# A change to a kernel

A Trainium2 kernel in Tile. Each change is traced through the code before it is run; then its result is given, and at the end why.

## The inputs

From the reference program:

~~~python
D_MODEL = 1024
BATCH = 1
SEQ = 256
DEPTH = 1
GRID_W = 64
CTX_LEN = 256
EPS = 1e-6
N_MOD = 6
D_HY = 512
HY_ORDER = 2
HY_BANDS = 16
HY_EMB = 1 + 2 * HY_BANDS
HY_FFN = 64
HY_DECAY_TARGET = 1e-2
HY_FAST_PCT = 0.3
HY_SLOW_PCT = 1.5
NA_HEADS = 8
HEAD_DIM = 64
D_NA = NA_HEADS * HEAD_DIM
WIN_ROWS = 8
WIN_COLS = 16
ROPE_THETA = 10000.0
NEG_INF = -1e30
PEER_HEADS = 8
PEER_N_KEYS = 128
PEER_N_EXPERTS = PEER_N_KEYS * PEER_N_KEYS
PEER_TOPK = 16
PEER_D_KEY = 256
PEER_D_HALF = PEER_D_KEY // 2
PEER_BLOCK = 128
COL_HY = 0
COL_Q = COL_HY + 3 * D_HY
COL_K = COL_Q + D_NA
COL_V = COL_K + D_NA
COL_G_HY = COL_V + D_NA
COL_G_NA = COL_G_HY + D_MODEL
N_PROJ = COL_G_NA + D_MODEL
DEPTH_2 = 2
N_HEADS = 8
HEAD_DIM_2 = 128
N_KV_HEADS = 2
Q_PER_KV = N_HEADS // N_KV_HEADS
ATTN_WIDTH = N_HEADS * HEAD_DIM_2
KV_WIDTH = N_KV_HEADS * HEAD_DIM_2
IDX_HEADS = 8
IDX_DIM = 64
TOPK_MAX = 256
Q_BLOCK = 128
ROPE_THETA_2 = 500000.0
ROPE_FRACTION = 4
SSD_EXPAND = 2
SSD_HEAD_DIM = 64
def setup_inputs(seed=0):
    out = dict(first_inputs(seed))
    for name, value in second_inputs(seed + 1).items():
        if name != "x":
            out[name + "_2"] = value
    return out
def setup_inputs(seed=0):
    import zlib
    import numpy as np
    out = dict(_drawn_inputs(seed))
    spreads = {}
    factors = {'q_norm_g': 5.428,
     'k_norm_g': 4.98,
     'na_rpb': 13.408,
     'ssd_conv_b_2': 4.934,
     'ssd_norm_w_2': 3.517,
     'ffn_conv_b_2': 5.364,
     'norm_final_w_2': 8.05,
     'hy_sin_freq': 3.373,
     'norm_ffn_w_2': 4.513}
    for name, (base, spread) in spreads.items():
        noise = np.random.default_rng([zlib.crc32(name.encode()), seed]).standard_normal(out[name].shape)
        drawn = base * np.exp(spread * noise) if base else spread * noise
        out[name] = jnp.asarray(drawn.astype(out[name].dtype))
    for name, factor in factors.items():
        out[name] = (out[name] * factor).astype(out[name].dtype)
    return out
~~~

## The kernel

This version passes the check below. Parts that the changes do not touch are left out, as marked.

~~~python
from contextlib import ExitStack
import numpy as np
import concourse.bass as bass
from concourse import mybir
F32 = mybir.dt.float32
F32R = mybir.dt.float32r
F16 = mybir.dt.float16
F8 = mybir.dt.float8e4
U32 = mybir.dt.uint32
I32 = mybir.dt.int32
AF = mybir.ActivationFunctionType
ALU = mybir.AluOpType
AX = mybir.AxisListType
PSUM = bass.MemoryType.PSUM
D = 1024
T = 256
KB = 8
EPS = 1e-6
NEG = -1e30
LOW = -3e38
N_ACT = 88
RING = 88
PACE = 1.4
CHUNKS = ((0, 32), (32, 88), (88, 128))
FFN = 2816
MIX = []
# ... lines 27 to 29 left out
NF = FFN // 128
def _units(w):
    k, n = w.shape
    return np.ascontiguousarray(
        w.reshape(k // 128, 128, n // 128, 128).transpose(2, 1, 0, 3)
    ).reshape(n // 128, 128, k)
def _units_wide(w):
    k, n = w.shape
    return np.ascontiguousarray(
        w.reshape(2, k // 256, 128, n // 256, 256).transpose(3, 0, 2, 1, 4)
    ).reshape(n // 128, 128, k)
def _col(v):
    return v.reshape(-1, 128).T
# ... lines 43 to 114 left out
def _pack_consts(names):
    c = _consts()
    off, cols, n = {}, [], 0
    for k in names:
        a = c[k]
        off[k] = (n, a.shape[1])
        n += a.shape[1]
        cols.append(a)
    return np.ascontiguousarray(np.concatenate(cols, 1)), off
C0 = ["ident", "ones", "one1", "feats"]
C1 = ["na_cos", "na_sin", "na_perm", "idft", "blk"]
CD = ["decay", "dft"]
# ... lines 127 to 129 left out
def _pack(i):
# ... lines 131 to 144 left out
    def rows(v):
        o = np.zeros((128, v.shape[1]), np.float32)
        o[: v.shape[0]] = v
        return o
    small = np.stack([i["hy_f1_b"][0], i["hy_f2_b"][0], i["hy_f3_b"][0], i["hy_sin_freq"][0]], 1)
    vec = [
# ... lines 151 to 156 left out
        ("qg", np.tile(i["q_norm_g"][0], 2)[:, None]),
        ("kg", np.tile(i["k_norm_g"][0], 2)[:, None]),
# ... lines 159 to 166 left out
    f["bv"] = np.ascontiguousarray(np.tile(b[None, V0:G0], (128, 1)))
# ... lines 168 to 176 left out
    def half(wt):
        k, n = wt.shape
        return np.ascontiguousarray(
            wt.reshape(4, 128, n // 256, 2, 128).transpose(2, 1, 3, 0, 4)
        ).reshape(n // 256, 128, 1024)
# ... lines 182 to 190 left out
    for l in range(2):
# ... lines 192 to 202 left out
        vec = [
# ... lines 204 to 211 left out
            ("dtb", np.tile(i["ssd_dt_bias_2"][l][None, :], (128, 1))),
            ("alog", np.tile(i["ssd_a_log_2"][l][None, :], (128, 1))),
            ("dsk", np.tile(i["ssd_d_2"][l][None, :], (128, 1))),
# ... lines 215 to 227 left out
def _offsets(widths):
    o, n = {}, 0
    for k, w in widths:
        o[k] = n
        n += w
    return o, n
# ... lines 234 to 237 left out
class Stream:
    def __init__(self, b, raw_bufs, hl_bufs, ahead):
        self.b = b
        self.units = []
        self.n_dma = 0
        self.n_split = 0
        self.pos = 0
        self.raw = {}
        self.hl = {}
        self.R = raw_bufs
        self.H = hl_bufs
        self.ahead = ahead
        self.side = {}
    def add(self, ap, split=True, lo="v"):
        self.units.append((ap, split, lo))
    def dma_to(self, n):
        nc = self.b.nc
        while self.n_dma < min(n, len(self.units)):
            ap = self.units[self.n_dma][0]
            w = ap.shape[1]
            t = self.b.wp.tile([128, 1024], F32, tag="wraw", name="wraw", bufs=self.R)
            self.b.tc.keep_in_program_order(nc.sync.dma_start(t[:, :w], ap))
            self.raw[self.n_dma] = t
            for f in self.side.pop(self.n_dma, ()):
                f()
            self.n_dma += 1
    def split_to(self, n):
        nc = self.b.nc
        while self.n_split < min(n, len(self.units)):
# ... lines 267 to 274 left out
            hi = self.b.wp.tile([128, 1024], F32R, tag="whi", name="whi", bufs=self.H)
            lo = self.b.wp.tile([128, 1024], F32R, tag="wlo", name="wlo", bufs=self.H)
# ... lines 277 to 279 left out
            self.hl[j] = (hi, lo)
    def next(self, width=128):
        j = self.pos
        self.pos += 1
        ap, split, _ = self.units[j]
        f = ap.shape[1]
        self.split_to(j + 1)
        self.dma_to(j + self.R)
        self.split_to(j + self.ahead)
        if not split:
            return self.raw.pop(j)[:, :f].rearrange("p (k n) -> p k n", n=width)
        hi, lo = self.hl.pop(j)
        return tuple(a[:, :f].rearrange("p (k n) -> p k n", n=width) for a in (hi, lo))
class Bg:
    def __init__(self):
        self.q = []
        self.purse = 0.0
        self.rotate = False
    def add(self, gen):
        self.q.append(gen)
    def step(self, n=1):
        for _ in range(n):
            for g in list(self.q):
                try:
                    next(g)
                except StopIteration:
                    self.q.remove(g)
    def spend(self, us):
        self.purse = min(self.purse + us, us) if self.purse > 0 else self.purse + us
        while self.purse > 0 and self.q:
            try:
                c = next(self.q[0])
            except StopIteration:
                self.q.pop(0)
                continue
            if c is None:
                break
            self.purse -= c
            if self.rotate:
                self.q.append(self.q.pop(0))
    def drain(self):
        while self.q:
            self.step()
def _run(gen):
    for _ in gen:
        pass
class Builder:
    def __init__(self, tc, I, out, dbg=None):
        self.tc = tc
        self.nc = tc.nc
        self.I = I
        self.out = out
        self.dbg = dbg or (lambda name, ap: None)
        self.bg = Bg()
        self.manual = False
    def mm(self, out, lhsT, rhs, start=True, stop=True):
        self.nc.tensor.matmul(out, lhsT, rhs, start=start, stop=stop)
    def mm3(self, out, w, x, kbs, first=True, last=True, ks=None):
        whi, wlo = w
        xhi, xlo = x
        seq = [(whi, xhi), (whi, xlo), (wlo, xhi)]
        n = 0
        for a, c in seq:
            for k in range(kbs):
                kx = k if ks is None else ks + k
                self.mm(out, a[:, k, :], c[:, kx, :], start=first and n == 0, stop=last and n == 3 * kbs - 1)
                n += 1
    def mm3t(self, out, ws, x, tsl):
        xhi, xlo = x
        n, k0, kn = 0, 0, sum(w[0].shape[1] for w in ws)
        for whi, wlo in ws:
            kbs = whi.shape[1]
            for a, c in ((whi, xhi), (whi, xlo), (wlo, xhi)):
                for k in range(kbs):
                    self.mm(out, c[:, k0 + k, tsl], a[:, k, :], start=n == 0, stop=n == 3 * kn - 1)
                    n += 1
            k0 += kbs
    def split(self, hi, lo, src, hi_eng="s"):
        nc = self.nc
        if hi_eng == "s":
            nc.scalar.activation(hi, src, AF.Copy)
        else:
            nc.vector.tensor_copy(hi, src)
        nc.vector.tensor_tensor(lo, src, hi.bitcast(F32), op=ALU.subtract)
    def shifted(self, hi, lo, tmp, x, mul, r, sh):
        nc = self.nc
        nc.vector.scalar_tensor_tensor(tmp, x, mul, r, op0=ALU.mult, op1=ALU.mult)
        nc.scalar.activation(hi, tmp, AF.Identity, bias=sh)
        nc.vector.scalar_tensor_tensor(lo, tmp, sh, hi.bitcast(F32), op0=ALU.add, op1=ALU.subtract)
    def rstd(self, ps, sq, r, x3):
        nc = self.nc
        for k in range(0, KB, 2):
            nc.scalar.activation(sq[:, k:k + 2, :], x3[:, k:k + 2, :], AF.Square)
        for k in range(KB):
            self.mm(ps, self.c0("ones"), sq[:, k, :], start=k == 0, stop=k == KB - 1)
        nc.vector.tensor_scalar_add(r, ps, EPS)
        nc.scalar.activation(r, r, AF.Sqrt)
        nc.vector.reciprocal(r, r)
    def c0(self, key):
        o = {"ident": 0, "ones": 128, "one1": 256, "feats": 384}[key]
        w = 256 if key == "feats" else 128
        return self.c0t[:, o:o + w]
    def build(self, stages=("first", "peer", "l0", "l1"), x_in=None, final=True):
        nc, tc, I = self.nc, self.tc, self.I
        with ExitStack() as ctx:
            if self.manual:
                ctx.enter_context(tc.manual_schedule())
            self.wp = ctx.enter_context(tc.tile_pool(name="wp", bufs=1))
            self.gp = ctx.enter_context(tc.tile_pool(name="gp", bufs=1))
            self.st = Stream(self, 5, 3, 3)
            self.dram = ctx.enter_context(tc.tile_pool(name="dram", bufs=1, space=bass.MemoryType.DRAM))
            self.c0t = self.gp.tile([128, 640], F32, name="c0t")
            self.ident = self.c0t[:, 0:128]
            self.xT = self.gp.tile([128, KB, T], F32, name="xT", tag="xs")
            self.mod = self.gp.tile([128, 48, 2], F32, name="mod")
            self.vec1 = self.gp.tile([128, V1N], F32, name="vec1")
            self.add_units(stages)
            if "first" in stages:
                self.first_block()
            else:
                nc.gpsimd.dma_start(self.c0t, I["c0"])
                nc.gpsimd.dma_start(self.vec1, I["vec1"])
                nc.gpsimd.dma_start(self.xT, I["x_in"].rearrange("p (k t) -> p k t", t=T))
                if "peer" in stages:
                    nc.gpsimd.dma_start(self.mod, I["mod_in"].rearrange("p (k t) -> p k t", t=2))
            if "peer" in stages:
                self.peer()
            with tc.tile_pool(name="c3", bufs=1) as cp:
                self.cp = cp
                c3t = cp.tile([128, 1920], F32, name="c3t")
                nc.gpsimd.dma_start(c3t, I["c3"])
                self.c3 = {}
                o = 0
                for k, w in (("a_cos", 256), ("a_sin", 256), ("a_perm", 128), ("i_cos", 256), ("i_sin", 256),
                             ("i_perm", 128), ("upper", 128), ("negmask", 512)):
                    self.c3[k] = c3t[:, o:o + w]
                    o += w
                self.identr = cp.tile([32, 32], F32R, name="identr")
                nc.vector.tensor_copy(self.identr, self.ident[0:32, 0:32])
                self.zp = cp.tile([128, 4, T + 4], F32, name="zp")
                nc.vector.memset(self.zp[:, :, 0:4], 0.0)
                for l in range(2):
                    if f"l{l}" in stages:
                        self.vec2 = cp.tile([128, V2N], F32, name="vec2", tag="vec2")
                        nc.gpsimd.dma_start(self.vec2, I[f"vec2{l}"])
                        self.mixer(l)
                        self.ffn(l)
                if final:
                    self.final()
            if not final:
                nc.sync.dma_start(self.out.rearrange("(k p) t -> p k t", p=128), self.xT)
    def add_units(self, stages):
        I, st = self.I, self.st
        if "first" in stages:
# ... lines 434 to 440 left out
            for n, u in enumerate(main):
                st.add(u)
                if n >= 4 and late:
                    st.add(I["w_ada"][late.pop(0)], split=False)
            assert not late
            for n in range(4):
# ... lines 447 to 451 left out
        if "peer" in stages:
# ... lines 453 to 456 left out
            for s in self.peer_order():
                st.add(I["pu"][s[1]] if s[0] == "u" else I["pv"][s[1]])
        for l in range(2):
            if f"l{l}" not in stages:
# ... lines 461 to 465 left out
            for kind, n in MIX:
                st.add(I[f"wn{l}"][n] if kind == "v" else w[n])
            for n in range(2, 18):
                st.add(I[f"wn{l}"][n])
            for n in range(39, 55):
                st.add(w[n])
            for n in range(8):
                st.add(I[f"wpa{l}"][n])
            for n in range(8):
                for h in range(2):
# ... lines 476 to 485 left out
    def peer_order(self):
        seq, u = [], N_ACT
        for v in range(128):
            while u < 128 and u < min(RING + v, N_ACT + (3 * v + 3) // 2):
                seq.append(("u", u))
                u += 1
            seq.append(("v", v))
        return seq
    def first_block(self):
        nc, tc, I, st, bg = self.nc, self.tc, self.I, self.st, self.bg
        v1 = lambda k, j=0: self.vec1[:, V1[k] + j:V1[k] + j + 1]
        with ExitStack() as ctx:
            ap_ = ctx.enter_context(tc.tile_pool(name="fa", bufs=1))
            ps = ctx.enter_context(tc.tile_pool(name="fps", bufs=1, space=PSUM))
            hxh = ap_.tile([128, KB, 2 * T], F32R, name="hxh", tag="hxh")
            hxl = ap_.tile([128, KB, 2 * T], F32R, name="hxl", tag="hxl")
            kall = self.xT.rearrange("p k t -> p (k t)").rearrange("p (a t) -> p a t", t=2 * T)
            kf = ap_.tile([128, 2, 2, 2, 512], F32, name="kf")
            c1t = ap_.tile([128, 1666], F32, name="c1t")
            dftt = ap_.tile([128, 1024], F32, name="dftt")
            bvt = ap_.tile([128, 512], F32, name="bvt")
# ... lines 507 to 511 left out
            cr = ap_.tile([128, D], F32, name="cr")
            self.junk = ap_.tile([128, D], F32, name="junk")
            bqk = ap_.tile([128, 8], F32, name="bqk")
            self.ada = []
            hz = ap_.tile([128, 12, T], F32, name="hz")
            dp = ctx.enter_context(tc.tile_pool(name="fd", bufs=1))
            def pacc(n=T):
                return ps.tile([128, n], F32, tag="acc", name="acc", bufs=2)
            cs = dp.tile([128, KB, 2], F32, name="cs")
            cr1 = dp.tile([128, D], F32, name="cr1", tag="yn")
            self.cr = (cr, cr1)
            xc = dp.tile([128, KB, 2 * T], F32, name="xc", tag="gates")
            f4 = dp.tile([64, 2048], F32, name="f4", tag="yh")
            dect = dp.tile([128, 1024], F32, name="dect", tag="on")
# ... lines 526 to 539 left out
            for j in range(2):
                for half in range(2):
                    a = ps.tile([128, 512], F32, tag=("acc", "hy")[j], name="crb", bufs=2)
# ... lines 543 to 546 left out
            sc = ps.tile([128, 8, 2], F32, tag="sc", name="ada", bufs=2)
            rst = [None, None]
            def rms(half):
                sq = dp.tile([128, KB, T], F32, tag="vn", name="sq")
                rst[half] = dp.tile([128, T], F32, tag="rpb", name=f"rstd{half}", bufs=2)
                self.rstd(ps.tile([128, T], F32, tag="aux", name="nrm", bufs=2), sq, rst[half],
                          xc[:, :, half * T:(half + 1) * T])
# ... lines 554 to 564 left out
            mul = dp.tile([128, KB, 2], F32, name="mul")
# ... lines 566 to 569 left out
            def modulate(half):
                sl = slice(half * T, (half + 1) * T)
                for k in range(KB):
                    self.shifted(hxh[:, k, sl], hxl[:, k, sl], xc[:, k, sl], xc[:, k, sl], mul[:, k, half:half + 1],
                                 rst[half], self.mod[:, k, half:half + 1])
                    yield
            def second():
                rms(1)
                yield
                yield from modulate(1)
# ... lines 580 to 594 left out
            qr = dp.tile([128, 4, T], F32, name="qr")
            vn = dp.tile([128, 4, 512], F32, name="vn", tag="vn")
            gates = dp.tile([128, 16, T], F32, name="gates", tag="gates")
            yh = dp.tile([128, 2, 4, T], F32R, name="yh", tag="yh")
            ms = dp.tile([128, 24, 2], F32, name="ms")
# ... lines 600 to 636 left out
            mh = ap_.tile([128, KB, T], F32R, name="mh", tag="hxh")
            ml = ap_.tile([128, KB, T], F32R, name="ml", tag="hxl")
# ... lines 639 to 658 left out
    def nxt(self, width=128):
        w = self.st.next(width)
        if self.ada and not self.st.units[self.st.pos][1]:
            self.ada_row(self.ada.pop(0), 1)
        return w
    def ada_row(self, n, cols):
        w = self.st.next(D)[:, 0, :]
        for j in range(cols):
            self.nc.vector.tensor_tensor_reduce(
                out=self.junk, in0=w, in1=self.cr[j], scale=1.0,
                scalar=self.vec1[:, V1["bada"] + n:V1["bada"] + n + 1], op0=ALU.mult, op1=ALU.add,
                accum_out=self.mod[:, n, j:j + 1])
    def filters(self, dp, ps, c1, f4, kf, v1):
# ... lines 672 to 674 left out
        for layer, (name, kk) in enumerate((("f1", 33), ("f2", 64), ("f3", 64))):
            a = ps.tile([64, T], F32, tag="aux", name="fm", bufs=2)
            self.mm(a, self.vec1[:kk, V1[name]:V1[name] + 64], cur)
            z = dp.tile([64, T], F32, tag="rt", name="fz", bufs=2)
            r = dp.tile([64, T], F32, tag="rt", name="fr", bufs=2)
# ... lines 680 to 686 left out
            h = dp.tile([64, T], F32, tag="fh", name="fh", bufs=2)
# ... lines 688 to 693 left out
        for o in range(2):
            hd = dp.tile([128, 2, 2, 512], F32, name="hd", tag="yf")
            nrm = ps.tile([128, 512], F32, tag="sc", name="nrm", bufs=2)
            for tt in range(2):
                for d in range(2):
                    a = ps.tile([128, 512], F32, tag="hy", name="hy", bufs=2)
# ... lines 700 to 702 left out
                    ab = dp.tile([128, 512], F32, tag="s", name="ab", bufs=2)
# ... lines 704 to 706 left out
            rn = dp.tile([128, 512], F32, name="rn", tag="cm")
            nc.vector.reciprocal(rn, nrm)
            nc.vector.memset(hd[0:1, 1, 0, :], 0.0)
            sm = dp.tile([128, 2, 512], F32, tag="yn", name="sm")
# ... lines 711 to 713 left out
            for r, src in ((0, sm), (1, hd[:, 1])):
                for ft in range(2):
                    a = ps.tile([128, 512], F32, tag="hy", name="hy", bufs=2)
# ... lines 717 to 721 left out
    def hy_conv(self, dp, a, n, hz, v1):
        nc = self.nc
        z = dp.tile([128, T + 2], F32, tag="hyz", name="hyz", bufs=2)
        nc.vector.memset(z[:, 0:1], 0.0)
        nc.vector.memset(z[:, T + 1:T + 2], 0.0)
        nc.scalar.activation(z[:, 1:T + 1], a, AF.Identity, bias=v1("bin", n))
        nc.scalar.activation(hz[:, n, :], z[:, 1:T + 1], AF.Identity, scale=v1("cw", 12 + n), bias=v1("cb", n))
        nc.vector.scalar_tensor_tensor(hz[:, n, :], z[:, 0:T], v1("cw", n), hz[:, n, :], op0=ALU.mult, op1=ALU.add)
        nc.vector.scalar_tensor_tensor(hz[:, n, :], z[:, 2:T + 2], v1("cw", 24 + n), hz[:, n, :], op0=ALU.mult, op1=ALU.add)
    def hyena(self, dp, ps, c1, hz, kf, yhh, yhl, v1):
# ... lines 732 to 734 left out
        for o in range(2):
            yn = dp.tile([128, 2, 512], F32, tag="yn", name="yn")
            for tt in range(2):
                a = ps.tile([128, 512], F32, tag="hy", name="hy", bufs=2)
# ... lines 739 to 742 left out
            yf = dp.tile([128, 2, 2, 512], F32, tag="yf", name="yf")
            for ft in range(2):
                pr = []
                for r in range(2):
                    a = ps.tile([128, 512], F32, tag="hy", name="hy", bufs=2)
# ... lines 748 to 751 left out
                t1 = dp.tile([128, 512], F32, tag="cm", name="cm")
# ... lines 753 to 760 left out
            for c in range(4):
                a = ps.tile([128, T], F32, tag="hy", name="hy", bufs=2)
# ... lines 763 to 774 left out
    def qk_evac(self, dp, ps, c1, a, dst, ms, bias, gain, gbias):
        nc = self.nc
        n = dst.shape[-1]
        sq = dp.tile([128, 512], F32, tag="s", name="qsq", bufs=2)
        nc.scalar.activation(dst, a, AF.Identity, scale=gain, bias=gbias)
        nc.scalar.activation(sq[:, :n], a, AF.Square, bias=bias)
        m = ps.tile([128, n // 128, 2], F32, tag="sc", name="ms", bufs=2)
# ... lines 782 to 785 left out
        r = ps.tile([128, T], F32, tag="aux", name="rot", bufs=2)
        self.mm(r, c1["na_perm"], w)
        t1 = dp.tile([128, T], F32, tag="rt", name="rt", bufs=2)
# ... lines 789 to 791 left out
    def qk_norm(self, dp, ps, kall, qr, ms):
# ... lines 793 to 797 left out
        for n in range(4):
            for dst, j0, nt in ((qr[:, n, :], 16 + n * 2, 2), (kall[:, n, :], n * 4, 4)):
                rb = dp.tile([128, 512], F32, tag="s", name="rb", bufs=2)
# ... lines 801 to 803 left out
                a = ps.tile([128, nt * 128], F32, tag="aux", name="rb", bufs=2)
# ... lines 805 to 808 left out
    def na_attn(self, dp, ps, qr, kall, vn, ny):
        nc, I = self.nc, self.I
        on = dp.tile([128, 2, 512], F32, name="on", tag="on")
        for hp in range(4):
            for qt in range(2):
                sc = []
                bts = []
                for e in range(2):
                    bt = dp.tile([128, T], F32, tag="rpb", name="rpb", bufs=2)
                    nc.gpsimd.dma_start(bt, I["rpb"][(hp * 2 + e) * 2 + qt])
                    p = slice(e * 64, e * 64 + 64)
                    a = ps.tile([128, 512], F32, tag="sc", name="sc", bufs=2)
# ... lines 821 to 825 left out
                for e in range(2):
                    a = sc[e]
                    s = dp.tile([128, 512], F32, tag="s", name="s", bufs=2)
                    mx = dp.tile([128, 5], F32, tag="mx", name="mx", bufs=4)
# ... lines 830 to 839 left out
                for e in range(2):
                    s, mx = pr[e]
                    h = hp * 2 + e
                    tp = ps.tile([128, 512], F32, tag="hy", name="tp", bufs=2)
                    for k in range(4):
                        nc.tensor.transpose(tp[:, k * 128:(k + 1) * 128], s[:, k * 128:(k + 1) * 128], self.ident)
                    pt = dp.tile([128, 512], F32, tag="pt", name="pt", bufs=2)
                    nc.scalar.activation(pt, tp, AF.Copy)
                    yield
                    oa = ps.tile([128, 64], F32, tag="aux", name="oa", bufs=2)
# ... lines 850 to 854 left out
        nyt = dp.tile([128, 2, 4, T], F32R, name="nyt", tag="vn")
        ny[0] = (nyt[:, 0], nyt[:, 1])
        nyh, nyl = ny[0]
        for c in range(4):
            tp = ps.tile([128, T], F32, tag="hy", name="tp", bufs=2)
# ... lines 860 to 863 left out
    def peer(self):
        nc, tc, I, st, bg = self.nc, self.tc, self.I, self.st, self.bg
        with ExitStack() as ctx:
            pp = ctx.enter_context(tc.tile_pool(name="pp", bufs=1))
            arena = pp.tile([128, RING, T], F32, name="arena")
            hh = pp.tile([128, KB, T], F32R, name="hh")
            hl = pp.tile([128, KB, T], F32R, name="hl")
            c2t = pp.tile([128, 144], F32, name="c2t")
            io16 = pp.tile([128, 128], F16, name="io16")
            ioq = pp.tile([128, 32, 8, 4], F16, name="ioq")
# ... lines 874 to 878 left out
            spill = self.dram.tile([128, KB, T], F32, name="spill")
            nc.gpsimd.dma_start(spill, xT)
            h = (hh, hl)
            eq = pp.tile([128, 3, T, 4], F16, name="eq")
            jT = pp.tile([128, T], F16, name="jT")
            r = pp.tile([128, T], F32, name="rstd")
            pb = ctx.enter_context(tc.tile_pool(name="ppb", bufs=1, space=PSUM))
            def up(i):
                a = pb.tile([128, T], F32, tag="acc", name="acc", bufs=2)
                self.mm3(a, st.next(), h, KB)
                nc.scalar.activation(arena[:, i % RING, :], a, AF.Gelu)
            def weights(a0, a1):
# ... lines 891 to 893 left out
                for t0 in range(0, T, 8):
                    o1 = pp.tile([128, 14, 32], F16, name="o1", tag="o1")[:, :m, :]
                    o = pp.tile([128, 2, 14, 32], F16, name="oh", tag="oh", bufs=2)[:, :, :m, :]
# ... lines 897 to 902 left out
                    a = pb.tile([128, 8, n], F32, tag="G", name="G", bufs=2)
# ... lines 904 to 912 left out
            def chunk(c):
                while nu[0] < CHUNKS[c][1]:
                    yield
                yield from weights(*CHUNKS[c])
                done[0] = c + 1
            with tc.tile_pool(name="pps", bufs=1, space=PSUM) as ps:
                sq = arena[:, 0:KB, :]
                hn = arena[:, KB:2 * KB, :]
                self.rstd(ps.tile([128, T], F32, tag="aux", name="nrm", bufs=2), sq, r, xT)
                mul = pp.tile([128, KB], F32, name="mul")
# ... lines 923 to 927 left out
                keys = self.gp.tile([128, 16, 128], F32, name="keys", tag="xs")
                nc.gpsimd.dma_start(keys, I["keys"].rearrange("p (a n) -> p a n", n=128))
                tk = Tables(self, pp, c2t)
                def scores(j, qs):
                    a = ps.tile([128, 2, 128], F32, tag="sc", name="sc", bufs=2)
                    for tt in range(2):
                        self.mm(a[:, tt, :], qs[:, tt * 128:(tt + 1) * 128], keys[:, j, :])
                    s = arena[:, 64 + j, :]
                    nc.scalar.activation(s, a.rearrange("p a n -> p (a n)"), AF.Copy)
                    bg.add(tk.choose(j, s))
                def prepare():
                    yield from tk.topk()
                    self.dbg("sel", tk.sel)
                    for q in range(4):
                        a = ps.tile([128, T], F32, tag="aux", name="aux", bufs=2)
# ... lines 943 to 949 left out
                    ohj = pp.tile([128, T, 128], F8, name="ohj", tag="ohj")
# ... lines 951 to 959 left out
                for j in range(16):
                    a = pb.tile([128, T], F32, tag="acc", name="acc", bufs=2)
# ... lines 962 to 978 left out
            with tc.tile_pool(name="pps2", bufs=1, space=PSUM) as ps:
                out = [ps.tile([128, 2, T], F32, name=f"po{n}") for n in range(4)]
                wt = self.gp.tile([128, KB, T], F32R, name="wt", tag="xs")
                order = self.peer_order()
                nsp = 0
                def wsplit(m):
                    self.split(wt[:, m % 4, :], wt[:, 4 + m % 4, :], arena[:, m % RING, :])
# ... lines 986 to 1006 left out
                self.xT = self.gp.tile([128, KB, T], F32, name="xT2", tag="xs")
# ... lines 1008 to 1013 left out
    def v2(self, k, j=0):
        return self.vec2[:, V2[k] + j:V2[k] + j + 1]
    def normed(self, pool, ps, hh, hl, wkey, scratch):
        nc = self.nc
        r = pool.tile([128, T], F32, tag="rst", name="rst")
        self.rstd(ps.tile([128, T], F32, tag="aux", name="nrm"), scratch, r, self.xT)
        for k in range(KB):
            hn = scratch[:, k, :]
            nc.vector.scalar_tensor_tensor(hn, self.xT[:, k, :], self.v2(wkey, k), r, op0=ALU.mult, op1=ALU.mult)
            self.split(hh[:, k, :], hl[:, k, :], hn)
    def causal_conv(self, pool, a, slot, taps, w, nb, wkey, bkey, n, tag):
        nc = self.nc
        z = self.zp[:, slot, :]
        nc.scalar.activation(z[:, 4:], a, AF.Copy)
        c = pool.tile([128, T], F32, tag=tag, name=tag, bufs=2)
        nc.scalar.activation(c, a, AF.Identity, scale=self.v2(wkey, (taps - 1) * nb + n), bias=self.v2(bkey, n))
        for j in range(taps - 1):
            s0 = 4 - (taps - 1) + j
            nc.vector.scalar_tensor_tensor(c, z[:, s0:s0 + T], self.v2(wkey, j * nb + n), c, op0=ALU.mult, op1=ALU.add)
        return c
    def mixer(self, l):
        nc, tc, I, st, bg, c3 = self.nc, self.tc, self.I, self.st, self.bg, self.c3
        with ExitStack() as ctx:
            mp = ctx.enter_context(tc.tile_pool(name=f"mx{l}", bufs=1))
            ps = ctx.enter_context(tc.tile_pool(name=f"mps{l}", bufs=1, space=PSUM))
            hh = mp.tile([128, KB, T], F32R, name="hh", tag="hh")
            hl = mp.tile([128, KB, T], F32R, name="hl", tag="hl")
            zs = mp.tile([128, 2, 2048], F32, name="zs")
            self.normed(mp, ps, hh, hl, "nm", zs[:, 0, :].rearrange("p (k t) -> p k t", t=T))
            h = (hh, hl)
            qT = mp.tile([128, 8, T], F32, name="qT", tag="qT")
            kT = mp.tile([128, 2, T], F32, name="kT")
            qi = mp.tile([128, 5, T], F32, name="qi", tag="qi")
            vn = mp.tile([128, 2, 256], F32, name="vn")
            dtw = mp.tile([128, 2, 40], F32, name="dtw")
            aT = [mp.tile([128, 8, T], F32R, name=f"aT{j}") for j in range(2)]
            bc = mp.tile([128, 8, T], F32, name="bc", tag="bc")
            xs = [mp.tile([128, 2, 512], F32, name=f"xs{g}", tag=f"xs{g}") for g in range(4)]
            xd = [None] * 4
            def acc(n=T):
                return ps.tile([128, n], F32, tag="acc", name="acc", bufs=2)
            def rope(t2, cos, sin, perm, rows):
                n = t2.shape[1]
                a = ps.tile([128, n, T], F32, tag="aux", name="rot")[:rows]
                for j in range(n):
                    self.mm(a[:, j, :], perm[:rows, :rows], t2[:rows, j, :])
                rt = mp.tile([128, 2, T], F32, tag="rt", name="rt")[:rows, :n]
                bcst = lambda x: x[:rows, None, :].to_broadcast([rows, n, T])
                nc.vector.tensor_tensor(rt, bcst(sin), a, op=ALU.mult)
                nc.vector.tensor_tensor(t2[:rows], t2[:rows], bcst(cos), op=ALU.mult)
                nc.vector.tensor_tensor(t2[:rows], t2[:rows], rt, op=ALU.add)
            late = []
            def flush(keep=0):
                while len(late) > keep:
                    late.pop(0)()
            ra = (c3["a_cos"], c3["a_sin"], c3["a_perm"], 32)
            ri = (c3["i_cos"], c3["i_sin"], c3["i_perm"], 128)
            for n in range(5):
                a = acc()
                self.mm3(a, st.next(), h, KB)
                flush()
                nc.scalar.activation(qi[:, n, :], a, AF.Copy)
                if n in (1, 3):
                    late.append(lambda n=n: rope(qi[:, n - 1:n + 1, :], *ri))
                elif n == 4:
                    late.append(lambda: rope(qi[:, 4:5, :], *ri))
            w = st.next(40)
            a = ps.tile([128, 2, 40], F32, tag="acc", name="acc", bufs=2)
# ... lines 1082 to 1092 left out
            for kind, n in MIX:
# ... lines 1094 to 1105 left out
                if kind == "q":
                    dst = qT[:, n, :] if n < 8 else kT[:, n - 8, :]
                    nc.scalar.activation(dst, a, AF.Copy)
                    if n % 2:
                        late.append(lambda n=n: rope(qT[:, n - 1:n + 1, :] if n < 8 else kT, *ra))
                    bg.spend(1.3)
                    continue
# ... lines 1113 to 1115 left out
                th = mp.tile([128, T], F32, tag="th", name="th", bufs=2)
                nc.scalar.activation(th, c, AF.Tanh, scale=0.5)
                if n >= 16:
                    nc.vector.scalar_tensor_tensor(bc[:, n - 16, :], th, 1.0, c, op0=ALU.add, op1=ALU.mult)
                else:
                    xst = mp.tile([128, T], F32, tag="xst", name="xst", bufs=2)
                    nc.vector.scalar_tensor_tensor(xst, th, 1.0, c, op0=ALU.add, op1=ALU.mult)
                    def tr(xst=xst, n=n):
                        tp = ps.tile([128, 2, 128], F32, tag="tp", name="tp")
                        for tt in range(2):
                            nc.tensor.transpose(tp[:, tt, :], xst[:, tt * 128:(tt + 1) * 128], self.ident)
                        nc.scalar.activation(xs[n // 4][:, :, (n % 4) * 128:(n % 4 + 1) * 128], tp, AF.Copy)
                    late.append(tr)
                bg.spend(0.2)
            flush()
            self.dbg(f"qT{l}", qT)
            self.dbg(f"bc{l}", bc)
            bg.drain()
            yT = [None] * 4
            self.zready = 0
            bg.add(self.dsa(mp, ps, l, qT, kT, masks, vn, aT))
            bg.add(self.ssd(mp, ps, l, sd, bc, xs, xd, zs, yT))
            for g in range(4):
                for u in range(2):
                    ws = [st.next(256), st.next(256)]
                    for tt in range(2):
                        a = acc()
                        self.mm3t(a, ws, h, slice(tt * 128, tt * 128 + 128))
                        zsl = zs[:, tt, g * 512 + u * 256:g * 512 + u * 256 + 256]
                        nc.scalar.activation(zsl, a, AF.Tanh, scale=0.5)
                        nc.vector.scalar_tensor_tensor(zsl, zsl, 1.0, a, op0=ALU.add, op1=ALU.mult)
                        if u == 1 and tt == 1:
                            self.zready = g + 1
                        bg.spend(1.1)
            while not self.adone:
                bg.spend(1.0)
            ga = mp.tile([128, 8, T], F32, name="ga")
            gs = mp.tile([128, 8, T], F32, name="gs", tag="qT")
            for n in range(16):
                a = acc()
                self.mm3(a, st.next(), h, KB)
                nc.scalar.activation((ga if n < 8 else gs)[:, n % 8, :], a, AF.Tanh, scale=0.5)
                bg.spend(1.4)
            for n in range(8):
                a = acc()
                self.mm3(a, st.next(), aT, KB)
                nc.vector.scalar_tensor_tensor(ga[:, n, :], ga[:, n, :], 1.0, a, op0=ALU.add, op1=ALU.mult)
                bg.spend(1.1)
            bg.drain()
            bg.rotate = False
            mh = mp.tile([128, KB, T], F32R, name="mh", tag="hh")
            ml = mp.tile([128, KB, T], F32R, name="ml", tag="hl")
            for n in range(8):
                a = acc()
                for half in range(2):
                    w = st.next()
                    i = 0
                    for p, q in ((0, 0), (0, 1), (1, 0)):
                        for k in range(8):
                            kk = half * 8 + k
                            self.mm(a, w[p][:, k, :], yT[kk // 4][q][:, kk % 4, :], start=half == 0 and i == 0,
                                    stop=half == 1 and i == 23)
                            i += 1
                nc.vector.scalar_tensor_tensor(gs[:, n, :], gs[:, n, :], 1.0, a, op0=ALU.add, op1=ALU.mult)
                nc.vector.tensor_tensor(gs[:, n, :], gs[:, n, :], ga[:, n, :], op=ALU.add)
                self.split(mh[:, n, :], ml[:, n, :], gs[:, n, :])
            for n in range(8):
                a = acc()
                self.mm3(a, st.next(), (mh, ml), KB)
                nc.vector.scalar_tensor_tensor(
                    self.xT[:, n, :], a, 0.5, self.xT[:, n, :], op0=ALU.mult, op1=ALU.add)
            self.dbg(f"xm{l}", self.xT)
    def dsa_index(self, mp, ps, qi, dtw, masks):
        nc, c3 = self.nc, self.c3
        neg = c3["negmask"].rearrange("p (a t) -> p a t", a=2)
        for qt in range(2):
            kr = 128 * (qt + 1)
            qs = slice(qt * 128, qt * 128 + 128)
            sc = mp.tile([128, T], F32, name=f"sc{qt}")[:, :kr]
            masks.append(sc)
            for hp in range(4):
                a = [ps.tile([128, T], F32, tag="bg", name="ix", bufs=2)[:, :kr] for _ in range(2)]
# ... lines 1198 to 1200 left out
                rl = mp.tile([128, 2, T], F32, tag="rt", name="rl")
                for e in range(2):
                    nc.scalar.activation(rl[:, e, :kr], a[e], AF.Relu)
                for e in range(2):
                    hd = hp * 2 + e
                    nc.vector.scalar_tensor_tensor(
                        sc, rl[:, e, :kr], dtw[:, qt, 32 + hd:33 + hd], neg[:, qt, :kr] if hd == 0 else sc,
                        op0=ALU.mult, op1=ALU.add)
                yield 0.4
            m8 = mp.tile([128, 8], F32, tag="m8", name="m8", bufs=2)
# ... lines 1211 to 1217 left out
    def dsa(self, mp, ps, l, qT, kT, masks, vn, aT):
        nc = self.nc
        B = lambda shape, name: ps.tile(shape, F32, tag="bg", name=name, bufs=2)
        self.adone = False
        for hd in range(8):
            for qt in range(2):
                kr = 128 * (qt + 1)
                qs = slice(qt * 128, qt * 128 + 128)
                a = B([128, T], "lg")[:, :kr]
                self.mm(a, qT[:, hd, qs], kT[:, hd // 4, :kr])
                p = mp.tile([128, T], F32, tag="pp", name="pp", bufs=2)[:, :kr]
                mx = mp.tile([128, 2], F32, tag="mx", name="mx", bufs=2)
                nc.vector.tensor_tensor_reduce(out=p, in0=a, in1=masks[qt], scale=float(128 ** -0.5), scalar=LOW,
                                               op0=ALU.add, op1=ALU.max, accum_out=mx[:, 0:1])
                nc.vector.tensor_scalar_mul(mx[:, 0:1], mx[:, 0:1], -1.0)
                nc.scalar.activation(p, p, AF.Exp, bias=mx[:, 0:1], accum_out=mx[:, 1:2])
                nc.vector.reciprocal(mx[:, 1:2], mx[:, 1:2])
                nc.vector.tensor_scalar_mul(p, p, mx[:, 1:2])
                yield 0.4
                tp = B([128, 2, 128], "tpp")
                for k in range(qt + 1):
                    nc.tensor.transpose(tp[:, k, :], p[:, k * 128:(k + 1) * 128], self.ident)
                pt = mp.tile([128, 2, 128], F32, tag="pt", name="pt", bufs=2)
                nc.scalar.activation(pt[:, :qt + 1], tp[:, :qt + 1], AF.Copy)
                yield 0.1
                o = B([128, 128], "pv")
                for k in range(qt + 1):
                    self.mm(o, vn[:, k, (hd // 4) * 128:(hd // 4 + 1) * 128], pt[:, k, :], start=k == 0, stop=k == qt)
                self.split(aT[0][:, hd, qs], aT[1][:, hd, qs], o)
                yield 0.1
        self.adone = True
        self.dbg(f"aT{l}", aT[0])
    def softplus(self, mp, x):
        nc = self.nc
        e, s, q = (mp.tile([128, 64], F32, name=f"sp{j}", tag=f"sp{j}") for j in range(3))
# ... lines 1253 to 1268 left out
    def ssd_decay(self, mp, ps, dtw, sd):
        nc, c3 = self.nc, self.c3
        B = lambda shape, name: ps.tile(shape, F32, tag="bg", name=name, bufs=2)
        vrow = lambda k: self.vec2[:, V2[k]:V2[k] + 32]
        b2 = lambda x: x[:, None, :].to_broadcast([128, 2, 32])
        dt = sd["dt"] = mp.tile([128, 2, 32], F32, name="dt")
        na = sd["na"] = mp.tile([128, 32], F32, name="na")
        nb = sd["nb"] = mp.tile([128, 3, 32], F32, name="nb")
        adt = mp.tile([128, 2, 32], F32, name="adt")
        csh = sd["csh"] = mp.tile([32, T], F32R, name="csh")
        csl = sd["csl"] = mp.tile([32, T], F32R, name="csl")
        nc.vector.tensor_tensor(dt, dtw[:, :, 0:32], b2(vrow("dtb")), op=ALU.add)
        yield 0.2
        for _ in self.softplus(mp, dt.rearrange("p a h -> p (a h)")):
# ... lines 1283 to 1292 left out
        csf = mp.tile([32, T], F32, name="csf")
# ... lines 1294 to 1303 left out
    def ssd(self, mp, ps, l, sd, bc, xs, xd, zs, yT):
        nc, c3 = self.nc, self.c3
        B = lambda shape, name: ps.tile(shape, F32, tag="bg", name=name, bufs=2)
        dt, na, nb, csh, csl = (sd[k] for k in ("dt", "na", "nb", "csh", "csl"))
        up = c3["upper"]
        cb = mp.tile([128, 4, 384], F32, name="cb")
# ... lines 1310 to 1318 left out
        xa = mp.tile([128, 2, 2, 512], F32, name="xa", tag="bc")
        for g in range(4):
            xd[g] = xa[:, g] if g < 2 else mp.tile([128, 2, 512], F32, name=f"xd{g}", tag=f"xd{g}")
# ... lines 1322 to 1327 left out
        for g in range(4):
            yp = [ps.tile([128, 512], F32, tag=f"y{lt}", name=f"y{lt}") for lt in range(2)]
            prev = None
            def out(hd, m):
                c = slice((hd % 8) * 64, (hd % 8) * 64 + 64)
                self.mm(yp[0][:, c], m[:, 0:128], xd[g][:, 0, c])
                self.mm(yp[1][:, c], m[:, 128:256], xd[g][:, 0, c], start=True, stop=False)
                self.mm(yp[1][:, c], m[:, 256:384], xd[g][:, 1, c], start=False, stop=True)
            for hd in range(g * 8, g * 8 + 8):
# ... lines 1337 to 1340 left out
                m = mp.tile([128, 384], F32, tag="me", name="me", bufs=2)
# ... lines 1342 to 1354 left out
            ss = mp.tile([128, 2], F32, tag="ss", name="ss", bufs=2)
# ... lines 1356 to 1375 left out
            yh = mp.tile([128, 4, T], F32R, name="yh", tag=f"xs{g}")
            yl = mp.tile([128, 4, T], F32R, name="yl", tag=("qi", "bc", "xd2", "xd3")[g])
# ... lines 1378 to 1388 left out
    def ffn(self, l):
        nc, tc, I, st = self.nc, self.tc, self.I, self.st
        with ExitStack() as ctx:
            mp = ctx.enter_context(tc.tile_pool(name=f"ff{l}", bufs=1))
            ps = ctx.enter_context(tc.tile_pool(name=f"fps{l}", bufs=1, space=PSUM))
            hh = mp.tile([128, KB, T], F32R, name="hh")
            hl = mp.tile([128, KB, T], F32R, name="hl")
            sq = mp.tile([128, KB, T], F32, name="sqf")
            self.normed(mp, ps, hh, hl, "nf", sq)
            out = [ps.tile([128, 2, T], F32, name=f"po{n}") for n in range(4)]
            mm_ = {}
            def down(i):
                w = st.next()
                bh, bl = mm_.pop(i)
                n = 0
                for a, b in ((w[0], bh), (w[0], bl), (w[1], bh)):
                    for d in range(KB):
                        first = i == 0 and n < KB and d % 2 == 0
                        last = i == NF - 1 and n >= 2 * KB and d % 2 == 1
                        nc.tensor.matmul(out[d // 2][:, d % 2, :], a[:, d, :], b, start=first, stop=last,
                                         skip_group_check=True)
                        n += 1
            for n in range(NF):
                cs = []
                for half in range(2):
                    a = ps.tile([128, T], F32, tag="acc", name="acc", bufs=3)
# ... lines 1415 to 1418 left out
                bh = mp.tile([128, T], F32R, tag="bh", name="bh", bufs=4)
                bl = mp.tile([128, T], F32R, tag="bl", name="bl", bufs=4)
# ... lines 1421 to 1429 left out
    def final(self):
        nc, tc = self.nc, self.tc
        with tc.tile_pool(name="fin", bufs=1) as fp, tc.tile_pool(name="fnp", bufs=1, space=PSUM) as ps:
            sq = fp.tile([128, KB, T], F32, name="sq")
            r = fp.tile([128, T], F32, name="r")
            self.rstd(ps.tile([128, T], F32, name="nrm"), sq, r, self.xT)
            ov = self.out.rearrange("(k p) t -> p k t", p=128)
            for k in range(KB):
                nc.vector.scalar_tensor_tensor(sq[:, k, :], self.xT[:, k, :], self.v2("nl", k), r, op0=ALU.mult, op1=ALU.mult)
                if k % 2:
                    nc.sync.dma_start(ov[:, k - 1:k + 1, :], sq[:, k - 1:k + 1, :])
class Tables:
    BLOCKS = ((0, 1, 16, 0), (1, 3, 8, 16), (4, 4, 4, 40), (8, 8, 1, 56))
    def __init__(self, b, pp, c2t):
        self.b, self.nc, self.c2t = b, b.nc, c2t
        self.scr = pp.tile([128, 8192], F32, name="scr", tag="ohj")
        self.off = 0
        self.chosen = 0
        q = lambda n: self.cut(n)
        self.tops = q(512).rearrange("p (t a k) -> p t a k", t=2, k=16)
        self.topi = q(512).rearrange("p (t a k) -> p t a k", t=2, k=16)
        self.s2 = [q(128), q(128)]
        self.cand = q(1024).rearrange("p (t h c) -> p t h c", t=2, h=8)
        self.c2 = [q(64), q(64)]
        self.best = q(256).rearrange("p (t h k) -> p t h k", t=2, h=8)
        self.pos = q(256).rearrange("p (t h k) -> p t h k", t=2, h=8)
        self.ab = q(256).bitcast(F16).rearrange("p (w n) -> p w n", w=2)
        self.iot = q(1024).bitcast(F16).rearrange("p (a n) -> p a n", a=16)
        w = q(1024)
        self.tmp = [w[:, j * 256:(j + 1) * 256] for j in range(4)]
        self.eqt = w.bitcast(F16).rearrange("p (a n) -> p a n", a=16)
        self.exp = q(1024).bitcast(F16).rearrange("p (a n) -> p a n", a=16)
        self.sel = q(1024).rearrange("p (t q n) -> p t q n", t=2, q=4)
        self.sm, self.g16 = q(16), q(64)
        self.nc.scalar.activation(self.iot, c2t[:, 128:144, None].to_broadcast([128, 16, 128]), AF.Copy)
    def cut(self, n):
        self.off += n
        assert self.off <= 8192
        return self.scr[:, self.off - n:self.off]
    def top16(self, v, ix, src, scratch):
        nc = self.nc
        nc.vector.max(v[:, 0:8], src)
        nc.vector.max_index(ix[:, 0:8], v[:, 0:8], src)
        nc.vector.match_replace(scratch, v[:, 0:8], src, LOW)
        nc.vector.max(v[:, 8:16], scratch)
        nc.vector.max_index(ix[:, 8:16], v[:, 8:16], scratch)
    def choose(self, j, s):
        for tt in range(2):
            self.top16(self.tops[:, tt, j, :], self.topi[:, tt, j, :].bitcast(U32), s[:, tt * 128:(tt + 1) * 128],
                       self.s2[tt])
        self.chosen += 1
        yield 2.0
# ... lines 1482 to 1545 left out
def kernel(**inputs):
# ... lines 1547 to 1552 left out
    for name, a in packed.items():
        a = np.ascontiguousarray(a)
        arrays[f"in_{name}"] = a
        aps[name] = nc.dram_tensor(f"in_{name}", a.shape, mybir.dt.from_np(a.dtype), kind="ExternalInput").ap()
    out = nc.dram_tensor("out_0", (D, T), F32, kind="ExternalOutput").ap()
# ... lines 1558 to 1562 left out
~~~

## The check

Each version is built for the chip and then run in the instruction-level simulator with its race detector on. The run must end, and the outputs must be finite and agree with the reference within bounds. A version can fail by a data race, a semaphore race, a deadlock, NaN or inf, wrong values, a read of memory that it has not written, or a refusal by the build. The simulator fills memory that was never written with NaN and refuses most reads of bytes that still belong to an earlier tile. Tile gives a tile its slot at its first write; tiles of one tag take their slots in the order in which the code first writes them, while other ready work may be reordered; a deadlock over slots is found when the kernel is built.

## Change 1, to the kernel above

~~~diff
--- before.py
+++ after.py
@@ -1150,7 +1150,7 @@
             while not self.adone:
                 bg.spend(1.0)
             ga = mp.tile([128, 8, T], F32, name="ga")
-            gs = mp.tile([128, 8, T], F32, name="gs", tag="qT")
+            gs = mp.tile([128, 8, T], F32, name="gs")
             for n in range(16):
                 a = acc()
                 self.mm3(a, st.next(), h, KB)
~~~

### Trace

1. The diff has one hunk, in `mixer`. `gs` loses `tag="qT"` and takes its own default tag `gs` in pool `mx{l}`, `bufs=1`. Shape `[128, 8, T]` F32 stays: 8·256·4 = 8192 B per partition. Tag `qT` keeps one tile. No PSUM bank, semaphore, index or loop changes.

2. Does `gs` still get written before it is read? `nc.scalar.activation((ga if n < 8 else gs)[:, n % 8, :], a, AF.Tanh, scale=0.5)` writes slices 0 to 7 at n = 8 to 15. The first read is `gs[:, n, :]` in the yT loop, at n = 0 after slice 0 was written at n = 8, and at n = 7 after n = 15. Every byte read has been written under that name.

3. Does losing the shared slot lose an order? The old tag made `gs` wait for the readers of `qT`, the last of them the `dsa` matmul `self.mm(a, qT[:, hd, qs], kT[:, hd // 4, :kr])`. With separate bytes nothing remains to protect. `while not self.adone: bg.spend(1.0)` still has `dsa` traced first. PSUM tag `acc` is used as before. Fewer slot waits cannot add a slot cycle here.

4. Operands: ScalarE reads PSUM and writes SBUF; VectorE takes `gs` from SBUF and `a` from PSUM. Both remain legal.

5. Does another 8192 B fit? The Trainium skill's SBUF page gives 224 KiB active and about 208 KiB usable after the 16 KiB descriptor scratch, taken here as about 212,800 B. The sum begins with the enclosing pools, which are all open during `mixer`.
wp: `Stream(self, 5, 3, 3)` gives wraw 5·4096 = 20480, whi 12288, wlo 12288: 45056.
gp: c0t 2560, xs 8192, mod 384: 11136, plus vec1.
c3: c3t 7680, identr 128, zp 4·260·4 = 4160: 11968, plus vec2.
Subtotal 68160.

6. Mixer pool, printed tags, in bytes:
hh and hl 16384; zs 16384; rst 1024; qT 8192; kT 2048; qi 5120; vn 2048; dtw 320: 51520.
aT0 and aT1 16384; bc (also xa) 8192; xs0 to xs3 16384; xd2 and xd3 8192: running 100672.
rt 2048; th 2048; xst 2048; ga 8192: 115008.
sc0 and sc1 2048; m8 64; pp 2048; mx 16; pt 2048: 121232.
sp0 to sp2 768; dt 256, na 128, nb 384, adt 256; csh, csl, csf 3072: 126096.
cb 6144; me 3072; ss 16: 135328.
The tile of `causal_conv` has a tag passed in a line left out, so it is not counted.

7. Before the change: 68160 + 135328 = 203488, leaving about 9,300 B for vec1, vec2, the conv tag and unseen tiles. That agrees with a passing build. After: 203488 + 8192 = 211680, leaving about 1,150 B.

8. How small can vec1 and vec2 be? vec1 from printed uses: three filter blocks of 64 columns (`V1[name]:V1[name] + 64`), bada 48, bin 12, cw 36 (`24 + n`, n to 11), cb 12: 300 columns, 1200 B. vec2: dtb, alog, dsk at 32 each, nm, nf, nl at 8 each, 120 columns, 480 B, before any convolution weight. Total 211680 + 1680 = 213360 B, already at least 368 B over. The conv weights have at least 24 channels, since `bc[:, n - 16, :]` takes n to 23. With even two taps and a bias that is 72 more columns, 288 B. A separate conv tag would add 2·1024 B. So the excess is at least 656 B and probably several KiB.

9. Could the limit be higher than 208 KiB? `peer` is another large phase: arena 90112, hh and hl 16384, ohj 32768, eq 6144, oh 3584, ioq 2048, rstd 1024, o1 896, c2t 576, jT 512, io16 256, mul 32: 154336. With wp 45056, gp 11136 and vec1 of at least 1200 it comes to 211728, or about 1,100 B below the limit taken in step 5. A ring of 88 packed so tightly fits this limit and shows no larger one.

10. Could lifetimes recover the space? The qT slot belongs to tag `qT`, which no later tile uses now; `ga` and `gs` have separate tags, and pool `mx{l}` closes only at the end of `mixer`. `first_block` and `peer` pools have closed and are not in the sum. Parts of `ssd`, `ssd_decay`, `softplus` and `_pack` are left out, but unseen tiles can only add to the total.

11. Weighing: dataflow, order and operands close cleanly. Space does not: the printed tags with minimal constant columns exceed the usable partition by a small certain margin and by a larger likely one. The remaining doubt is the exact usable limit. The forecast is that the build will refuse the mixer's pool for want of SBUF, before anything is simulated.

Verdict before the run: the build refuses it (chance of passing: 7 in 100).

### Result

The version was refused by the build.

~~~text
ValueError: Not enough space for pool "mx0" with 142.25 kb per partition, max_allocated=0 in MemoryType.SB. There was 138.1875 kb per partition left
  Pool allocated at kernel.py:1037
  line 1559, in kernel: Builder(tc, aps, out).build()
  line 384, in build: with ExitStack() as ctx:
~~~

## Trying a fix

Step 8 found this shortage and step 10 the idle `qT` slot. The message's "mx0" wants 142.25 kb with 138.1875 kb left, 4.0625 kb short; `gs` added 8 kb. Putting equal-sized `ga` in that slot recovers all 8 kb and leaves `gs` separate.

~~~diff
--- before.py
+++ after.py
@@ -1150,5 +1150,5 @@
             while not self.adone:
                 bg.spend(1.0)
-            ga = mp.tile([128, 8, T], F32, name="ga")
+            ga = mp.tile([128, 8, T], F32, name="ga", tag="qT")
             gs = mp.tile([128, 8, T], F32, name="gs")
             for n in range(16):
~~~

The pool drops to 134.25 kb, under the 138.1875 kb left. The new risk is that `ga` is first written at n = 0, eight iterations before `gs` was. The `adone` loop has already traced every `dsa` read of `qT`, and `ssd` does not receive `qT`, so the slot wait needs nothing traced later. `mx1` has the same printed shapes. A hidden reader of `qT` is unlikely, so a pass is expected. Chance of passing: 96 in 100.

The patched version passed the check.

The run confirms that `mx0` and the later pools now fit and that `ga` in the `qT` slot brings no deadlock, race or wrong value; the patched version was not run on a chip. The patch cures the fault for the check. It gives up a separate slot for `ga`: its first write now waits for the last `dsa` read of `qT`, a wait that came at n = 8 with the shared `gs`. `gs` keeps its own bytes.

## Why change 1 failed

The deciding rule is that a pool is sized as the sum over its tags of `bufs` times the largest tile, and that the sum must fit in what the enclosing pools leave. The code and the refusal settle it. In the passing kernel the shared tag `qT` protected these lines: `gs` took the slot after the last use of the `qT` tile, so both cost one slot.

On a chip. The build refuses this version, so no program exists and nothing reaches a chip.

The trace in hindsight. Steps 5 to 8 decided it. Recounted: 68160 B outside the pool without `vec1` and `vec2`, 135328 B of printed mixer tags, and 143520 B (140.16 KiB) with `gs`. The message says 145664 B, so 2144 B were uncounted: likely the conv tag's 2·1024 B and 96 B of unseen tiles or padding. Step 8's "at least 656 B and probably several KiB" is borne out by 4160 B. Steps 8 and 9 rested on lower bounds for the constant widths and on the usable limit taken in step 5. The result settles that the pool does not fit: 141504 B were left, which with a limit of about 208 KiB would mean about 71,300 B outside the pool, hence about 3,150 B for `vec1`, `vec2` and any padding. The limit itself is not printed. The patched version bears out step 10's remark that the `qT` slot stood idle: `ga` fits in it.

To carry over. When a change takes a tag away from a tile that shared another tile's slot, and the tile takes a default tag of its own, add `bufs` times the tile's bytes to its pool, less whatever the old tag shrinks by, and compare with what the enclosing pools leave, for this pool and for any pool opened inside it. Here the spare was 3.9375 KiB and the tile needed 8 KiB.
